# A change to a kernel

A Trainium2 kernel in raw Bass. Each change is traced through the code before it is run; then its result is given, and at the end why.

## The inputs

From the reference program:

~~~python
D_MODEL = 1024
BATCH = 1
SEQ = 512
DEPTH = 1
DEC_BATCH = 1
DEC_SEQ = 1024
PAST_LEN = 128
D_MIX = D_MODEL
A_WIDTH = D_MIX // 2
B_WIDTH = D_MIX - A_WIDTH
CHUNK = 128
A_HEADS = 4
A_HEAD_DIM = A_WIDTH // A_HEADS
POOL_WINDOWS = (2, 4, 8, 16)
B_GROUPS = len(POOL_WINDOWS)
B_GROUP_DIM = B_WIDTH // B_GROUPS
N_GROUPS = 4
EXPERTS_PER_GROUP = 8
N_EXPERTS = N_GROUPS * EXPERTS_PER_GROUP
TOP_K = 2
D_EXPERT = D_MODEL // 2
ROW_BLOCK = 128
N_MOD = 6
LN_EPS = 1e-5
ALPHA = (2.0 * DEPTH) ** 0.25
BETA = (8.0 * DEPTH) ** -0.25
kernel_name = "hybrid_sgu_pool_hmoe_encoder"
_drawn_inputs = setup_inputs
def setup_inputs(seed: int = 0) -> dict:
    key = jax.random.key(seed)
    ks = jax.random.split(key, 26)
    L = DEPTH
    def nrm(k, shape, s):
        return jax.random.normal(k, shape, jnp.float32) * s
    return {
        "x_prompt": nrm(ks[0], (BATCH, SEQ, D_MODEL), 1.0),
        "x_sample": nrm(ks[1], (DEC_BATCH, DEC_SEQ, D_MODEL), 1.0),
        "c_prompt": nrm(ks[2], (BATCH, D_MODEL), 1.0),
        "c_sample": nrm(ks[3], (DEC_BATCH, D_MODEL), 1.0),
        "w_ada": nrm(ks[4], (L, D_MODEL, N_MOD * D_MODEL), D_MODEL ** -0.5),
        "b_ada": nrm(ks[5], (L, N_MOD * D_MODEL), 0.02),
        "w_in": nrm(ks[6], (L, D_MODEL, 2 * A_WIDTH + B_WIDTH), D_MODEL ** -0.5),
        "v_norm_g": 1.0 + nrm(ks[7], (L, A_WIDTH), 0.02),
        "v_norm_b": nrm(ks[8], (L, A_WIDTH), 0.02),
        "w_spatial": nrm(ks[9], (L, A_HEADS, CHUNK, CHUNK), CHUNK ** -0.5),
        "b_spatial": 1.0 + nrm(ks[10], (L, A_HEADS, CHUNK), 0.1),
        "w_pool": nrm(ks[11], (L, B_GROUPS, B_GROUP_DIM, B_GROUP_DIM), B_GROUP_DIM ** -0.5),
        "pool_scale": 1.0 + nrm(ks[12], (L, B_WIDTH), 0.1),
        "w_out": nrm(ks[13], (L, D_MIX, D_MODEL), BETA * D_MIX ** -0.5),
        "ln1_g": 1.0 + nrm(ks[14], (L, D_MODEL), 0.02),
        "ln1_b": nrm(ks[15], (L, D_MODEL), 0.02),
        "w_route_group": nrm(ks[16], (L, D_MODEL, N_GROUPS), D_MODEL ** -0.5),
        "b_route_group": nrm(ks[17], (L, N_GROUPS), 0.01),
        "w_route_expert": nrm(ks[18], (L, D_MODEL, N_EXPERTS), D_MODEL ** -0.5),
        "b_route_expert": nrm(ks[19], (L, N_GROUPS, EXPERTS_PER_GROUP), 0.01),
        "w_gate_up": nrm(ks[20], (L, N_EXPERTS, D_MODEL, 2 * D_EXPERT), D_MODEL ** -0.5),
        "w_down": nrm(ks[21], (L, N_EXPERTS, D_EXPERT, D_MODEL), BETA * D_EXPERT ** -0.5),
        "ln2_g": 1.0 + nrm(ks[22], (L, D_MODEL), 0.02),
        "ln2_b": nrm(ks[23], (L, D_MODEL), 0.02),
    }
def setup_inputs(seed=0):
    import zlib
    import numpy as np
    out = dict(_drawn_inputs(seed))
    spreads = {}
    factors = {'v_norm_g': 5.944,
     'v_norm_b': 8.0,
     'b_route_group': 20.694,
     'b_route_expert': 13.566,
     'ln2_g': 7.961,
     'ln2_b': 8.214,
     'b_spatial': 3.036,
     'pool_scale': 2.76}
    for name, (base, spread) in spreads.items():
        noise = np.random.default_rng([zlib.crc32(name.encode()), seed]).standard_normal(out[name].shape)
        drawn = base * np.exp(spread * noise) if base else spread * noise
        out[name] = __import__('jax').numpy.asarray(drawn.astype(out[name].dtype))
    for name, factor in factors.items():
        out[name] = (out[name] * factor).astype(out[name].dtype)
    return out
~~~

## The kernel

This version passes the check below. Parts that the changes do not touch are left out, as marked.

~~~python
from contextlib import ExitStack
import concourse.bass as bass
from concourse import mybir
F32 = mybir.dt.float32
F32R = mybir.dt.float32r
I32 = mybir.dt.int32
ACT = mybir.ActivationFunctionType
ALU = mybir.AluOpType
AX = mybir.AxisListType
P = 128
D = 1024
KD = D // P
SEQS = (512, 1024)
T = sum(SEQS)
NT = T // P
SEQ_TILES = ((0, SEQS[0] // P), (SEQS[0] // P, NT))
# ... lines 17 to 21 left out
NE = NG * EPG
DE = D // 2
KE = DE // P
NMOD = 6
EPS = 1e-5
ALPHA = 2.0 ** 0.25
PAIRS = 2 * T
MAXBLK = (PAIRS + NE * P) // P
TAB = MAXBLK + 2
NO_ROW = 4096.0
# ... lines 32 to 37 stand in the diff
        self.eng, self.sem, self.carrier, self.base, self.n = eng, sem, carrier, 0, 0
    def done(self, ins):
        ins.then_inc(self.sem, 1)
        self.n += 1
    def sync(self):
        self.eng.wait_ge(self.sem, self.base + self.n)
    def sync_apart(self):
        self.sync()
        self.eng.sem_inc(self.carrier, 1)
# ... lines 47 to 53 left out
def encoder(nc, ins, outs):
    ctx = ExitStack()
    with ctx:
        names = []
        def sem(name):
            names.append(name)
            return ctx.enter_context(nc.semaphore(name))
        base = (nc.sbuf_base + 63) // 64 * 64
        top = nc.sbuf_usable_end
        class Region:
            def __init__(self, start):
                self.at = start
            def take(self, name, shape, dt=F32):
                n = 4
                for s in shape[1:]:
                    n *= s
                t = nc.alloc_sbuf_tensor_at(name, list(shape), dt, offset=self.at)
                self.at += (n + 31) // 32 * 32
                assert self.at <= top, (name, self.at - top)
                return t
        KB = 1024
        W0 = base
        Z0 = W0 + 96 * KB
        C0 = Z0 + 48 * KB
        r = Region(W0)
        win_h = r.take("win_h", [P, KD, 3 * AW], F32R)
        win_l = r.take("win_l", [P, KD, 3 * AW], F32R)
        r = Region(W0)
        wout_h = r.take("wout_h", [P, KD, D], F32R)
# ... lines 83 to 95 stand in the diff
        r = Region(Z0)
        z2T = r.take("z2T", [P, NT, KD, P])
# ... lines 98 to 115 stand in the diff
        band_next = r.take("band_next", [P, len(WINDOWS), P])
        w_spT = r.take("w_spT", [P, HEADS, P])
# ... lines 118 to 122 left out
        B0 = r.at
# ... lines 124 to 132 left out
        p_old = r.take("p_old", [P, AW])
        pooledT = r.take("pooledT", [P, len(WINDOWS), P])
# ... lines 135 to 140 stand in the diff
        c_in = r.take("c_in", [2 * KD, P])
        c_act = r.take("c_act", [2 * KD, P])
        cT = r.take("cT", [P, 2 * KD])
        r = Region(C1)
# ... lines 145 to 148 left out
        h2 = r.take("h2", [P, D])
# ... lines 150 to 181 left out
        before = r.take("before", [P, NT + 1, NE])
# ... lines 183 to 192 left out
        blk_f = r.take("blk_f", [P, 2, NT])
# ... lines 194 to 200 stand in the diff
        act_s = r.take("act_s", [P, DE])
        act_a = r.take("act_a", [P, DE])
        aT_h = r.take("aT_h", [P, KE, P], F32R)
        aT_l = r.take("aT_l", [P, KE, P], F32R)
        y_sb = r.take("y_sb", [P, D])
# ... lines 206 to 217 stand in the diff
        ln2_g = r.take("ln2_gb", [P, D])
# ... lines 219 to 222 left out
        nmr2 = [r.take(f"nmr2_{s}", [P, 1]) for s in range(2)]
# ... lines 224 to 229 stand in the diff
        def x_rows(q, t):
            return x_in[q][bass.ds((t - SEQ_TILES[q][0]) * P, P), :]
# ... lines 232 to 236 left out
        w_gu = ins["w_gate_up"][0].rearrange("e (k p) n -> e p k n", p=P)
        w_dn = ins["w_down"][0].rearrange("e (k p) n -> e p k n", p=P)
        S = {n: sem(n) for n in (
# ... lines 240 to 242 left out
            " mod1_loaded x_loaded h_ready xT_made hT_h_made hT_l_made v_made v_gelu v_stats v_rs"
# ... lines 244 to 266 stand in the diff
            sp.dma_start(c_in[0:KD, :], ins["c_prompt"].rearrange("a (k p) -> (a k) p", p=P)).then_inc(S["c_loaded"], 16)
# ... lines 268 to 270 left out
            for j in range(N_ADA):
                for kk in range(KD // CH):
                    if n >= 3:
                        sp.wait_ge(ada_used, n - 2)
                    sp.dma_start(ada[n % 3][:], w_ada[:, kk * CH:(kk + 1) * CH, j * SILU_N:(j + 1) * SILU_N]).then_inc(ada_loaded[n % 3], 16)
                    n += 1
                if j == 0:
                    for dst, src in ((vg[:], bcast(ins["v_norm_g"], AW)), (vb[:], bcast(ins["v_norm_b"], AW)),
# ... lines 279 to 283 left out
                        sp.dma_start(dst, src).then_inc(S["small_loaded"], 16)
# ... lines 285 to 309 left out
            for k in range(KD):
                if k >= 4:
                    sp.wait_ge(S["wout_l_made"], k - 3)
# ... lines 313 to 323 left out
            def second(t, q, first=False):
                if not first:
                    sp.wait_ge(S["res_ready"], t)
                sp.dma_start(xr[:], x_rows(q, t)).then_inc(S["xr_loaded"], 16)
# ... lines 328 to 333 stand in the diff
                store_h2(t - 1)
# ... lines 335 to 337 left out
            with sp.Fori(5, NT) as t:
# ... lines 339 to 397 stand in the diff
            st.done(pool.memset(ident[:], 0.0))
            st.sync()
            nc.gpsimd.affine_select(out=ident[:], in_=ident[:], compare_op=ALU.not_equal, fill=1.0, base=0,
                                    pattern=[[-1, P]], channel_multiplier=1).then_inc(S["ident_made"], 1)
            st.done(pool.memset(half_neg[:], -0.5))
# ... lines 403 to 405 left out
            for g, w in enumerate(WINDOWS):
# ... lines 407 to 413 left out
            def modulate(t):
# ... lines 415 to 425 left out
                nc.gpsimd.tensor_tensor(xs[:], xs[:], sh1[:], ALU.add).then_inc(S["h_ready"], 1)
            def v_power(t):
                pool.wait_ge(S["v_stats"], t + 1)
                nc.gpsimd.tensor_tensor(v_rstd[:], v_mv[:, 1:2], half_neg[:], ALU.pow).then_inc(S["v_rs"], 1)
# ... lines 430 to 441 left out
            def second(t):
                pool.wait_ge(S["var_ready"], t + 1)
                nc.gpsimd.tensor_tensor(rstd[:], mv[:, 1:2], half_neg[:], ALU.pow).then_inc(S["rstd_ready"], 1)
                pool.wait_ge(S["x1_ready"], t + 1)
                if not (isinstance(t, int) and t == 0):
                    pool.wait_ge(S["h2_stored"], 16 * t)
                    pool.wait_ge(S["h2T_made"], t)
                st.done(nc.gpsimd.tensor_tensor(h2[:], x1[:, t, :] if isinstance(t, int) else x1[:, bass.ds(t, 1), :].rearrange("p a n -> p (a n)"), sc2b[:], ALU.mult))
                st.sync()
                nc.gpsimd.tensor_tensor(h2[:], h2[:], sh2b[:], ALU.add).then_inc(S["h2_ready"], 1)
# ... lines 452 to 467 left out
            pool.wait_ge(S["h2_stored"], 16 * NT)
# ... lines 469 to 485 left out
            n_blocks = pool.value_load(block_n[0:1, 0:1], min_val=NE, max_val=MAXBLK)
            last_block = pool.value_load(block_n[0:1, 1:2], min_val=NE - 1, max_val=MAXBLK - 1)
            def gather(i, first=False):
# ... lines 489 to 491 left out
                nc.gpsimd.tensor_copy(g_idx[:], table_i[:, 0, bass.ds(i, 1)]).then_inc(S["idx_ready"], 1)
                pool.wait_ge(S["idx_ready"], i + 1)
                pool.sem_inc(S["pool_carrier"], 1)
                nc.gpsimd.indirect_dma_start(out=xg[:], out_offset=None, in_=h2_d,
                                             in_offset=bass.IndirectOffsetOnAxis(ap=g_idx[:, 0:1], axis=0)).then_inc(S["gathered"], 16)
            def scatter(i):
                pool.wait_ge(S["y_ready"], i)
                pool.wait_ge(S["y_scattered"], 16 * i)
                nc.gpsimd.tensor_copy(s_idx[:], table_i[:, 1, bass.ds(i, 1)]).then_inc(S["y_idx"], 1)
                nc.gpsimd.tensor_copy(s_w[:], table[:, 2, bass.ds(i, 1)]).then_inc(S["y_idx"], 1)
                pool.wait_ge(S["y_idx"], 2 * i + 2)
                pool.wait_ge(S["y_ready"], i + 1)
                pool.sem_inc(S["pool_carrier"], 1)
# ... lines 505 to 514 left out
            pool.sem_inc(S["pool_carrier"], 1)
            def f_power(t, s):
                pool.wait_ge(S["f_var"], t + 1)
                nc.gpsimd.tensor_tensor(rstd2[s][:], mv2[s][:, 1:2], half_neg[:], ALU.pow).then_inc(S["f_rstd"], 1)
            def f_add(i, s):
                pool.wait_ge(S["f_gained"], 2 * i + s + 1)
                if not isinstance(i, int):
                    pool.wait_ge(S[f"f_stored_{s}"], 16 * i)
                nc.gpsimd.tensor_tensor(fin[s][:], r2[s][:], ln2_b[:], ALU.add).then_inc(S["f_ready"], 1)
# ... lines 524 to 533 left out
            for s in range(2):
                pool.wait_ge(S["f_gained"], NT - 1 + s)
                pool.wait_ge(S[f"f_stored_{s}"], 16 * (NT // 2 - 1))
                nc.gpsimd.tensor_tensor(fin[s][:], r2[s][:], ln2_b[:], ALU.add).then_inc(S["f_ready"], 1)
        @block.scalar
        def _(act):
# ... lines 540 to 542 left out
            nc.scalar.activation(cT[:], ps[0][:, 0:2 * KD], ACT.Copy).then_inc(S["cT_copied"], 1)
            act.wait_ge(S["wspT_made"], 1)
            nc.scalar.activation(w_spT[:], ps[1][:].rearrange("p (h q) -> p h q", h=HEADS), ACT.Copy).then_inc(S["wspT_copied"], 1)
            for k in range(KD):
                act.wait_ge(win_loaded[k], 16)
                nc.scalar.activation(win_h[:, k, :], win_raw[k % 2][:], ACT.Copy).then_inc(S["win_h_made"], 1)
# ... lines 549 to 555 left out
            def z_tile(t, s, nxt, prev):
# ... lines 557 to 571 left out
                nc.scalar.activation(p_sb[s][:], ps[4][:], ACT.Copy).then_inc(S["p_copied"], 1)
            def copy_aT(t):
                act.wait_ge(S["aT_made"], t + 1)
                dst = z2T[:, t, 0:4, :] if isinstance(t, int) else z2T[:, bass.ds(t, 1), 0:4, :].rearrange("p a k m -> p (a k) m")
                nc.scalar.activation(dst, ps[6][:].rearrange("p (k m) -> p k m", k=4), ACT.Copy).then_inc(S["aT_copied"], 1)
# ... lines 577 to 585 left out
            for k in range(KD):
                act.wait_ge(wout_loaded[k], 16)
                nc.scalar.activation(wout_h[:, k, :], wout_raw[k % 4][:], ACT.Copy).then_inc(S["wout_h_made"], 1)
            act.wait_ge(S["b_copied"], NT)
            def high_z(t, s):
                if not (isinstance(t, int) and t < 2):
                    act.wait_ge(S["mix_made"], t - 1)
                src = z2T[:, t, :, :] if isinstance(t, int) else z2T[:, bass.ds(t, 1), :, :].rearrange("p a k m -> p (a k) m")
                nc.scalar.activation(z2_h[s][:], src, ACT.Copy).then_inc(S["z2_h_made"], 1)
            def normalise(t):
                act.wait_ge(S["shift_ready"], t + 1)
                nc.scalar.activation(res[:], res[:], ACT.Identity, scale=rstd[:, 0:1], bias=nmr[:, 0:1]).then_inc(S["res_normed"], 1)
            def copy_h2T(t):
                act.wait_ge(S["h2T_made"], t + 1)
# ... lines 600 to 603 left out
                last.then_inc(S["h2T_copied"], 1)
# ... lines 605 to 611 left out
            with act.Fori(1, NT // 2 - 1) as i:
# ... lines 613 to 620 left out
            act.wait_ge(S["g_shifted"], 1)
# ... lines 622 to 637 stand in the diff
                    act.wait_ge(S["act_ready"], i)
                nc.scalar.activation(act_s[:], ps[0][:], ACT.Silu).then_inc(S["silu_made"], 1)
            def high_aT(i):
                act.wait_ge(S["aT_e_made"], i + 1)
                nc.scalar.activation(aT_h[:], ps[4][:].rearrange("p (k m) -> p k m", k=KE), ACT.Copy).then_inc(S["aT_h_made"], 1)
            def high_xT(i):
                act.wait_ge(S["xgT_made"], i + 1)
                for b in range(2):
                    last = nc.scalar.activation(xT_h[:, 4 * b:4 * b + 4, :], ps[2 + b][:].rearrange("p (k m) -> p k m", k=4), ACT.Copy)
                last.then_inc(S["xT_h_made"], 1)
            def weigh(i):
                act.wait_ge(S["dn_used"], 2 * i + 2)
                act.wait_ge(S["y_idx"], 2 * i + 2)
                act.wait_ge(S["y_scattered"], 16 * i)
# ... lines 652 to 658 stand in the diff
            for c in range(2):
                high_dn(0, c)
            n_blocks = act.value_load(block_n[0:1, 0:1], min_val=NE, max_val=MAXBLK)
            last_block = act.value_load(block_n[0:1, 1:2], min_val=NE - 1, max_val=MAXBLK - 1)
            def expert_of(i):
                return act.value_load(block_e[0:1, bass.ds(i, 1)], min_val=0, max_val=NE - 1)
            high_xT(0)
            def expert_block(i, first=False):
# ... lines 667 to 682 stand in the diff
                expert_block(i)
            weigh(last_block)
# ... lines 685 to 693 stand in the diff
            nv = nc.vector
            dve.wait_ge(S["consts_made"], 1)
            for g, w in enumerate(WINDOWS):
                h = w // 2
                st.done(nv.tensor_scalar(bands[:, 0, g, :], band_prev[:, 0, :], float(h), float(w), ALU.add, ALU.min))
                st.done(nv.tensor_scalar(bands[:, 2, g, :], band_prev[:, 0, :], -1.0, float(P + h), ALU.mult, ALU.add))
# ... lines 700 to 716 left out
            for j in range(N_ADA):
                dve.wait_ge(ada_used, (j + 1) * KD // CH)
                c = slice(j * SILU_N, (j + 1) * SILU_N)
                nv.tensor_tensor(mod[:, c], ps[2 + j % 2][0:2, :], b_ada_sb[:, c], ALU.add).then_inc(S["mod_row"], 1)
            for k in range(KD):
                dve.wait_ge(S["win_h_made"], k + 1)
                nv.tensor_tensor(win_l[:, k, :], win_raw[k % 2][:], win_h[:, k, :].bitcast(F32), ALU.subtract).then_inc(S["win_l_made"], 1)
# ... lines 724 to 731 left out
            def b_out(t):
                dve.wait_ge(S["b_made"], t + 1)
                dst = z2T[:, t, 4:8, :] if isinstance(t, int) else z2T[:, bass.ds(t, 1), 4:8, :].rearrange("p a k m -> p (a k) m")
                nv.tensor_tensor(dst, ps[6][:].rearrange("p (k m) -> p k m", k=4),
                                 pool_s[:, :, None].to_broadcast([P, 4, P]), ALU.mult).then_inc(S["b_copied"], 1)
# ... lines 737 to 740 left out
                nv.tensor_copy(pooledT[:], ps[7][:].rearrange("p (g m) -> p g m", g=4)).then_inc(S["pooled_copied"], 1)
            def z_tile(t, s, nxt, b2, pl):
# ... lines 743 to 750 left out
                nv.tensor_scalar(v_mv[:, 1:2], v_mv[:, 1:2], EPS, None, ALU.add).then_inc(S["v_stats"], 1)
# ... lines 752 to 756 left out
                nv.tensor_tensor(v_sb[:], v_sb[:], vb[:], ALU.add).then_inc(S["v_normed"], 1)
# ... lines 758 to 784 left out
            for k in range(KD):
                dve.wait_ge(S["wout_h_made"], k + 1)
                nv.tensor_tensor(wout_l[:, k, :], wout_raw[k % 4][:], wout_h[:, k, :].bitcast(F32), ALU.subtract).then_inc(S["wout_l_made"], 1)
            def low_z(t, s):
                dve.wait_ge(S["z2_h_made"], t + 1)
                src = z2T[:, t, :, :] if isinstance(t, int) else z2T[:, bass.ds(t, 1), :, :].rearrange("p a k m -> p (a k) m")
                nv.tensor_tensor(z2_l[s][:], src, z2_h[s][:].bitcast(F32), ALU.subtract).then_inc(S["z2_l_made"], 1)
            def second(t, s):
                dve.wait_ge(S["mix_made"], t + 1)
                if not (isinstance(t, int) and t == 0):
                    dve.wait_ge(S["x1_ready"], t)
# ... lines 796 to 800 left out
                nv.scalar_tensor_tensor(res[:], xr[:], ALPHA, res[:], ALU.mult, ALU.add).then_inc(S["res_ready"], 1)
# ... lines 802 to 807 left out
                nv.tensor_scalar(mv[:, 1:2], mv[:, 1:2], EPS, None, ALU.add).then_inc(S["var_ready"], 1)
                dve.wait_ge(S["rstd_ready"], t + 1)
                nv.scalar_tensor_tensor(nmr[:], mv[:, 0:1], -1.0, rstd[:], ALU.mult, ALU.mult).then_inc(S["shift_ready"], 1)
# ... lines 811 to 815 left out
                nv.tensor_tensor(dst, res[:], ln_b[:], ALU.add).then_inc(S["x1_ready"], 1)
# ... lines 817 to 855 left out
            nv.tensor_tensor(g_a[:], G, gmax[:, :, None].to_broadcast([P, NT, NG]), ALU.subtract).then_inc(S["g_shifted"], 1)
# ... lines 857 to 865 left out
            nv.tensor_tensor(both[:], oh[0][:], oh[1][:], ALU.add).then_inc(S["sel_ready"], 1)
            nv.tensor_tensor(v2[:], v2[:], v1[:], ALU.subtract).then_inc(S["top_diff"], 1)
# ... lines 868 to 901 left out
            nv.tensor_copy(block_e[:], eid_f[:]).then_inc(S["eid_ready"], 1)
# ... lines 903 to 925 left out
            with dve.Fori(1, NT) as i:
# ... lines 927 to 931 left out
            step(nv.tensor_scalar(table[:, 1, :], table[:, 1, :], NO_ROW, None, ALU.add))
# ... lines 933 to 942 stand in the diff
                    dve.wait_ge(S["aT_e_made"], i)
                nv.tensor_tensor(act_a[:], ps[1][:], act_s[:], ALU.mult).then_inc(S["act_ready"], 1)
            def low_aT(i):
                dve.wait_ge(S["aT_h_made"], i + 1)
                nv.tensor_tensor(aT_l[:], ps[4][:].rearrange("p (k m) -> p k m", k=KE), aT_h[:].bitcast(F32), ALU.subtract).then_inc(S["aT_l_made"], 1)
            def low_xT(i):
                dve.wait_ge(S["xT_h_made"], i + 1)
                for b in range(2):
                    last = nv.tensor_tensor(xT_l[:, 4 * b:4 * b + 4, :], ps[2 + b][:].rearrange("p (k m) -> p k m", k=4),
                                            xT_h[:, 4 * b:4 * b + 4, :].bitcast(F32), ALU.subtract)
                last.then_inc(S["xT_l_made"], 1)
            n_blocks = dve.value_load(block_n[0:1, 0:1], min_val=NE, max_val=MAXBLK)
            def expert_of(i):
                return dve.value_load(block_e[0:1, bass.ds(i, 1)], min_val=0, max_val=NE - 1)
# ... lines 957 to 961 left out
            def expert_block(i, first=False):
                e, e_next = expert_of(i), expert_of(i + 1)
# ... lines 964 to 975 left out
            expert_block(0, first=True)
            with dve.Fori(1, n_blocks) as i:
                expert_block(i)
            dve.wait_ge(S["last_loaded"], 64)
            def f_sum(i, s, q):
                t = 2 * i + s
                dve.wait_ge(S["y_summed"], t + 1)
                if not (isinstance(i, int) and i == 0):
                    dve.wait_ge(S["f_ready"], t - 1)
                for b in range(2):
# ... lines 986 to 993 stand in the diff
                st.sync_apart()
                st.done(nv.bn_aggr(mv2[s][:], stat2[:].rearrange("p a b -> p (a b)")))
                st.sync()
                nv.tensor_scalar(mv2[s][:, 1:2], mv2[s][:, 1:2], EPS, None, ALU.add).then_inc(S["f_var"], 1)
            def f_gain(t, s):
                dve.wait_ge(S["f_scaled"], t + 1)
                nv.tensor_tensor(r2[s][:], r2[s][:], ln2_g[:], ALU.mult).then_inc(S["f_gained"], 1)
            def f_offset(t, s):
                dve.wait_ge(S["f_rstd"], t + 1)
                nv.scalar_tensor_tensor(nmr2[s][:], mv2[s][:, 0:1], -1.0, rstd2[s][:], ALU.mult, ALU.mult).then_inc(S["f_shift"], 1)
# ... lines 1004 to 1018 left out
        def _(pe):
            mm = nc.tensor.matmul
            def three(out, lh, ll, rh, rl, start, stop):
                mm(out, lh, rh, start=start, stop=False)
                mm(out, lh, rl, start=False, stop=False)
                return mm(out, ll, rh, start=False, stop=stop)
            pe.wait_ge(S["ident_made"], 1)
            pe.wait_ge(S["c_silu"], 1)
            nc.tensor.transpose(ps[0][:, 0:2 * KD], c_act[:], ident[0:2 * KD, 0:2 * KD]).then_inc(S["cT_made"], 1)
# ... lines 1028 to 1124 left out
            with pe.Fori(3, NT // 2 - 1) as i:
# ... lines 1126 to 1128 left out
            z_tile(NT - 1, 1, False, True, True)
            w_pool_mm(NT - 2)
# ... lines 1131 to 1137 stand in the diff
                if first:
                    for k in range(KD):
                        pe.wait_ge(S["wout_l_made"], k + 1)
                        for b in range(2):
                            c = slice(512 * b, 512 * (b + 1))
# ... lines 1143 to 1159 stand in the diff
                    pe.wait_ge(S["logit_read"], t)
                for k in range(KD):
                    last = mm(ps[6][:, 0:NG + NE], h2T[:, k, :], router_w[:, k, :], start=k == 0, stop=k == KD - 1)
                last.then_inc(S["logit_made"], 1)
            pe.wait_ge(S["b_copied"], NT)
# ... lines 1165 to 1177 stand in the diff
                route(t)
# ... lines 1179 to 1192 left out
            def x_transposes(i):
# ... lines 1194 to 1196 left out
                for k in range(KD):
                    last = nc.tensor.transpose(ps[2 + k // 4][:, (k % 4) * P:(k % 4 + 1) * P], xg[:, k * P:(k + 1) * P], ident[:])
                last.then_inc(S["xgT_made"], 1)
            def gate_up(i, e):
                pe.wait_ge(S["xT_l_made"], i + 1)
                if not (isinstance(i, int) and i == 0):
# ... lines 1203 to 1213 stand in the diff
                if not (isinstance(i, int) and i == 0):
                    pe.wait_ge(S["aT_l_made"], i)
                for k in range(KE):
                    last = nc.tensor.transpose(ps[4][:, k * P:(k + 1) * P], act_a[:, k * P:(k + 1) * P], ident[:])
                last.then_inc(S["aT_e_made"], 1)
            def down(i, e):
                pe.wait_ge(S["aT_l_made"], i + 1)
# ... lines 1221 to 1231 stand in the diff
            n_blocks = pe.value_load(block_n[0:1, 0:1], min_val=NE, max_val=MAXBLK)
            last_block = pe.value_load(block_n[0:1, 1:2], min_val=NE - 1, max_val=MAXBLK - 1)
            def expert_of(i):
                return pe.value_load(block_e[0:1, bass.ds(i, 1)], min_val=0, max_val=NE - 1)
# ... lines 1236 to 1239 left out
            with pe.Fori(1, n_blocks) as i:
                e_before, e = expert_of(i - 1), expert_of(i)
# ... lines 1242 to 1246 left out
            yl = [S["y_loaded_0"], S["y_loaded_1"]]
            def y_sum(i, s):
                t = 2 * i + s
                pe.wait_ge(yl[s], 32 * (i + 1))
                if not (isinstance(i, int) and i == 0):
                    pe.wait_ge(S["f_taken"], t - 1)
# ... lines 1253 to 1256 left out
                last.then_inc(S["y_summed"], 1)
# ... lines 1258 to 1266 left out
def kernel(**inputs):
# ... lines 1268 to 1272 left out
    for name in INPUTS:
        a = np.ascontiguousarray(inputs[name])
        arrays[f"in_{name}"] = a
        ins[name] = nc.dram_tensor(f"in_{name}", a.shape, mybir.dt.from_np(a.dtype), kind="ExternalInput").ap()
# ... lines 1277 to 1280 left out
~~~

## The check

Each version is built for the chip and then run in the instruction-level simulator with its race detector on. The run must end, and the outputs must be finite and agree with the reference within bounds. A version can fail by a data race, a semaphore race, a deadlock, NaN or inf, wrong values, a read of memory that it has not written, or a refusal by the build. The simulator fills memory that was never written with NaN and refuses most reads of bytes that still belong to an earlier tile.

## Change 1, to the kernel above

~~~diff
--- before.py
+++ after.py
@@ -32,6 +32,8 @@
 FAR = 1e30
 SILU_N = 512
 CH = 4
+GU_SLOTS = 7
+DN_SLOTS = 4
 N_ADA = NMOD * D // SILU_N
 class Steps:
     def __init__(self, eng, sem, carrier):
@@ -83,13 +85,12 @@
         wout_l = r.take("wout_l", [P, KD, D], F32R)
         wout_raw = [r.take(f"wout_raw{s}", [P, D]) for s in range(4)]
         r = Region(W0)
-        gu_h, gu_l = [], []
-        for c in range(4):
-            gu_h.append(r.take(f"gu_h{c}", [P, 2, D], F32R))
-            gu_l.append(r.take(f"gu_l{c}", [P, 2, D], F32R))
-        raw_g = [r.take(f"raw_g{s}", [P, 2, D]) for s in range(2)]
-        raw_d = [r.take(f"raw_d{s}", [P, 2, D]) for s in range(2)]
-        assert r.at <= Z0
+        gu_raw = r.take("gu_raw", [P, GU_SLOTS, 2, D])
+        gu_h = r.take("gu_h", [P, GU_SLOTS, 2, D], F32R)
+        dn_raw = r.take("dn_raw", [P, DN_SLOTS, 2, D])
+        assert r.at <= C0
+        gu_l = Region(W0).take("gu_l", [P, GU_SLOTS, 2, D], F32R)
+        dn_l = Region(W0 + 2 * GU_SLOTS * 2 * D * 4).take("dn_l", [P, DN_SLOTS, 2, D], F32R)
         r = Region(Z0)
         ada = [r.take(f"ada{s}", [P, CH, SILU_N]) for s in range(3)]
         b_ada_sb = r.take("b_ada_sb", [2, NMOD * D])
@@ -98,18 +99,19 @@
         r = Region(Z0)
         x1 = r.take("x1", [P, NT, D])
         r = Region(C0)
-        ident = r.take("ident", [P, P])
         router_w = r.take("router_w", [P, KD, NG + NE])
         router_b = r.take("router_b", [P, NG + NE])
-        half_neg = r.take("half_neg", [P, 1])
         C1 = r.at
-        TOP0 = top // 32 * 32 - 3328
+        TOP0 = top // 32 * 32 - 3744
         r = Region(TOP0)
         logits = r.take("logits", [P, NT, NG + NE])
         table = r.take("table", [P, 3, TAB])
         table_i = r.take("table_i", [P, 2, TAB], I32)
         block_e = r.take("block_e", [1, TAB], I32)
         block_n = r.take("block_n", [1, 2], I32)
+        KEPT0 = r.at
+        ident = r.take("ident", [P, P])
+        half_neg = r.take("half_neg", [P, 1])
         r = Region(C1)
         bands = r.take("bands", [P, 3, len(WINDOWS), P])
         band_prev = r.take("band_prev", [P, len(WINDOWS), P])
@@ -135,6 +137,7 @@
         v_stat = r.take("v_stat", [P, 6])
         v_mv = r.take("v_mv", [P, 2])
         v_rstd = r.take("v_rstd", [P, 1])
+        assert r.at <= KEPT0
         r = Region(B0)
         mod = r.take("mod", [2, NMOD * D])
         win_raw = [r.take(f"win_raw{s}", [P, 3 * AW]) for s in range(2)]
@@ -194,7 +197,8 @@
         in_f = r.take("in_f", [P, 2, NT])
         pick_r = [r.take(f"pick_r{s}", [P, P]) for s in range(2)]
         pick_b = [r.take(f"pick_b{s}", [P, 3, TAB]) for s in range(2)]
-        r = Region(C1)
+        r = Region(C0)
+        dn_h = r.take("dn_h", [P, DN_SLOTS, 2, D], F32R)
         xg = r.take("xg", [P, D])
         xT_h = r.take("xT_h", [P, KD, P], F32R)
         xT_l = r.take("xT_l", [P, KD, P], F32R)
@@ -206,12 +210,11 @@
         g_idx = r.take("g_idx", [P, 1], I32)
         s_idx = r.take("s_idx", [P, 1], I32)
         s_w = r.take("s_w", [P, 1])
-        dn_h = [r.take(f"dn_h{c}", [P, 2, D], F32R) for c in range(2)]
-        dn_l = [r.take(f"dn_l{c}", [P, 2, D], F32R) for c in range(2)]
         assert r.at <= TOP0
         r = Region(W0)
         y0 = [r.take(f"y0_{s}", [P, D]) for s in range(2)]
         y1 = [r.take(f"y1_{s}", [P, D]) for s in range(2)]
+        x1t = [r.take(f"x1t{s}", [P, D]) for s in range(2)]
         r2 = [r.take(f"r2_{s}", [P, D]) for s in range(2)]
         fin = [r.take(f"fin{s}", [P, D]) for s in range(2)]
         g2b = [r.take(f"g2b{q}", [P, D]) for q in range(2)]
@@ -224,6 +227,7 @@
         ps = [ctx.enter_context(nc.psum_tensor(f"bank{b}", [P, 512], F32)) for b in range(8)]
         mod_d = nc.dram_tensor("mod_rows", (2, NMOD * D), F32).ap()
         h2_d = nc.dram_tensor("h2_rows", (T, D), F32).ap()
+        x1_d = nc.dram_tensor("x1_rows", (T, D), F32).ap()
         y_d = nc.dram_tensor("y_rows", (PAIRS, D), F32).ap()
         x_in = (ins["x_prompt"][0], ins["x_sample"][0])
         y_out = (outs[0][0], outs[1][0])
@@ -244,23 +248,29 @@
             " v_normed u_made u_gelu p_made p_kept p_copied s_made a_ready aT_made aT_copied pooled"
             " pooled_copied b_made b_copied"
             " mod2_loaded xr_loaded wout_h_made wout_l_made z2_h_made z2_l_made mix_made res_normed"
-            " res_ready var_ready rstd_ready shift_ready x1_ready h2_ready h2_stored h2T_made h2T_copied"
+            " res_ready var_ready rstd_ready shift_ready x1_ready x1_stored h2_ready h2_stored h2T_made h2T_copied"
             " logit_made logit_read mod2_used"
             " rt_consts g_shifted g_exp top_diff top_exp sel_ready ranks_made pick_ready pick_used"
             " tab_made tab_ready eid_ready"
             " idx_ready gathered xgT_made xT_h_made xT_l_made gu_split_h gu_split_l dn_split_h"
             " dn_split_l gu_used dn_used silu_made act_ready aT_e_made aT_h_made aT_l_made y_ready"
             " y_idx y_scattered"
-            " last_loaded y_loaded_0 y_loaded_1 y_summed f_taken f_var f_rstd f_shift f_gained f_ready"
+            " last_loaded y_loaded_0 y_loaded_1 x1_loaded_0 x1_loaded_1 y_summed f_taken f_var f_rstd f_shift f_gained f_ready"
             " f_stored_0 f_stored_1"
-            " f_scaled dve_steps pool_steps dve_carrier pool_carrier"
+            " f_scaled dve_steps pool_steps dve_carrier pool_carrier sp_carrier"
         ).split()}
         ada_loaded = [sem(f"ada_loaded{s}") for s in range(3)]
         ada_used = sem("ada_used")
         win_loaded = [sem(f"win_loaded{k}") for k in range(KD)]
         wout_loaded = [sem(f"wout_loaded{k}") for k in range(KD)]
-        raw_g_loaded = [sem(f"raw_g_loaded{s}") for s in range(2)]
-        raw_d_loaded = [sem(f"raw_d_loaded{s}") for s in range(2)]
+        gu_loaded = [sem(f"gu_loaded{c}") for c in range(4)]
+        dn_loaded = [sem(f"dn_loaded{c}") for c in range(2)]
+        def gu_slot(buf, e, c):
+            n = (4 * e + c) % GU_SLOTS
+            return buf[:, n, :, :] if isinstance(n, int) else buf[:, bass.ds(n, 1), :, :].rearrange("p a k n -> p (a k) n")
+        def dn_slot(buf, e, c):
+            n = (2 * e + c) % DN_SLOTS
+            return buf[:, n, :, :] if isinstance(n, int) else buf[:, bass.ds(n, 1), :, :].rearrange("p a k n -> p (a k) n")
         block = ctx.enter_context(nc.Block())
         @block.sync
         def _(sp):
@@ -328,6 +338,8 @@
             def store_h2(t):
                 sp.wait_ge(S["h2_ready"], t + 1)
                 sp.dma_start(h2_d[bass.ds(t * P, P), :], h2[:]).then_inc(S["h2_stored"], 16)
+                xt = x1[:, t, :] if isinstance(t, int) else x1[:, bass.ds(t, 1), :].rearrange("p a n -> p (a n)")
+                sp.dma_start(x1_d[bass.ds(t * P, P), :], xt).then_inc(S["x1_stored"], 16)
             second(0, 0, first=True)
             with sp.Fori(1, 4) as t:
                 second(t, 0)
@@ -339,59 +351,71 @@
                 second(t, 1)
                 store_h2(t - 1)
             store_h2(NT - 1)
-            def load_gu(e, c, wait=True):
-                if wait:
-                    sp.wait_ge(S["gu_split_l"], 4 * e + c - 1)
-                sp.dma_start(raw_g[c % 2][:], w_gu[e, :, 2 * c:2 * c + 2, :]).then_inc(raw_g_loaded[c % 2], 16)
-            def load_dn(e, c, wait=True):
-                if wait:
-                    sp.wait_ge(S["dn_split_l"], 2 * e + c - 1)
-                sp.dma_start(raw_d[c][:], w_dn[e, :, 2 * c:2 * c + 2, :]).then_inc(raw_d_loaded[c], 16)
-            sp.wait_ge(S["wout_l_made"], KD)
-            for c in range(2):
-                load_gu(0, c, wait=False)
-            for c in range(2):
-                load_dn(0, c, wait=False)
-            for c in (2, 3):
-                load_gu(0, c)
-            for c in range(4):
-                load_gu(1, c)
-            with sp.Fori(1, NE - 1) as e:
-                for c in range(2):
-                    load_dn(e, c)
-                for c in range(4):
-                    load_gu(e + 1, c)
-            for c in range(2):
-                load_dn(NE - 1, c)
+            def load_gu(e, c):
+                if not (isinstance(e, int) and e == 0):
+                    sp.wait_ge(gu_loaded[c], 16 * e)
+                if not isinstance(e, int):
+                    sp.sem_inc(S["sp_carrier"], 1)
+                src = w_gu[e, :, 2 * c:2 * c + 2, :] if isinstance(e, int) else w_gu[bass.ds(e, 1), :, 2 * c:2 * c + 2, :].rearrange("a p k n -> p (a k) n")
+                sp.dma_start(gu_slot(gu_raw, e, c), src).then_inc(gu_loaded[c], 16)
+            def load_dn(e, c):
+                if not (isinstance(e, int) and e == 0):
+                    sp.wait_ge(dn_loaded[c], 16 * e)
+                if not isinstance(e, int):
+                    sp.sem_inc(S["sp_carrier"], 1)
+                src = w_dn[e, :, 2 * c:2 * c + 2, :] if isinstance(e, int) else w_dn[bass.ds(e, 1), :, 2 * c:2 * c + 2, :].rearrange("a p k n -> p (a k) n")
+                sp.dma_start(dn_slot(dn_raw, e, c), src).then_inc(dn_loaded[c], 16)
+            sp.wait_ge(S["mix_made"], NT)
+            sp.wait_ge(S["x1_stored"], 16 * NT)
+            for n in range(GU_SLOTS):
+                load_gu(n // 4, n % 4)
+            for n in range(DN_SLOTS):
+                load_dn(n // 2, n % 2)
             sp.wait_ge(S["eid_ready"], 1)
             n_blocks = sp.value_load(block_n[0:1, 0:1], min_val=NE, max_val=MAXBLK)
+            def expert_of(i):
+                return sp.value_load(block_e[0:1, bass.ds(i, 1)], min_val=0, max_val=NE - 1)
+            def refill(i, first=False):
+                e, e_next = expert_of(i), expert_of(i + 1)
+                with sp.If(e < e_next):
+                    sp.wait_ge(S["gu_used"], 4 * i + 1)
+                    sp.sem_inc(S["sp_carrier"], 1)
+                    load_gu(e_next, 3)
+                    with sp.If(e_next < NE - 1):
+                        for c in range(3):
+                            sp.wait_ge(S["gu_used"], 4 * i + c + 2)
+                            sp.sem_inc(S["sp_carrier"], 1)
+                            load_gu((e_next + 1).with_bounds(min_val=0, max_val=NE - 1), c)
+                if not first:
+                    with sp.If(expert_of(i - 1) < e):
+                        with sp.If(e < NE - 1):
+                            for c in range(2):
+                                sp.wait_ge(S["dn_used"], 2 * i + c - 1)
+                                sp.sem_inc(S["sp_carrier"], 1)
+                                load_dn((e + 1).with_bounds(min_val=0, max_val=NE - 1), c)
+            refill(0, first=True)
+            with sp.Fori(1, n_blocks) as i:
+                refill(i)
             sp.wait_ge(S["y_ready"], n_blocks)
             for dst, src in ((g2b[0], mod_d[0:1, 5 * D:6 * D]), (g2b[1], mod_d[1:2, 5 * D:6 * D]),
                              (ln2_g, ins["ln2_g"]), (ln2_b, ins["ln2_b"])):
                 sp.dma_start(dst[:], bcast(src, D)).then_inc(S["last_loaded"], 16)
+            def load_x1(t, s):
+                sp.dma_start(x1t[s][:], x1_d[bass.ds(t * P, P), :]).then_inc(S[f"x1_loaded_{s}"], 16)
+            def load_y(t, s):
+                sp.dma_start(y0[s][:], y_d[bass.ds(t * P, P), :]).then_inc(S[f"y_loaded_{s}"], 16)
+                sp.dma_start(y1[s][:], y_d[bass.ds(T + t * P, P), :]).then_inc(S[f"y_loaded_{s}"], 16)
+            load_x1(0, 0)
+            load_x1(1, 1)
             sp.wait_ge(S["y_scattered"], n_blocks * 16)
-            yl = [S["y_loaded_0"], S["y_loaded_1"]]
-            def load_y(t, s):
-                sp.dma_start(y0[s][:], y_d[bass.ds(t * P, P), :]).then_inc(yl[s], 16)
-                sp.dma_start(y1[s][:], y_d[bass.ds(T + t * P, P), :]).then_inc(yl[s], 16)
-            def next_y(t, s):
-                sp.wait_ge(S["y_summed"], t - 1)
-                load_y(t, s)
-            def store_y(t, s, q):
-                sp.wait_ge(S["f_ready"], t + 1)
-                sp.dma_start(y_out[q][bass.ds((t - SEQ_TILES[q][0]) * P, P), :], fin[s][:]).then_inc(S[f"f_stored_{s}"], 16)
             load_y(0, 0)
             load_y(1, 1)
-            for q, (lo, hi) in enumerate(SEQ_TILES):
-                last = hi if hi < NT else NT - 2
-                with sp.Fori(lo // 2, last // 2) as i:
-                    for s in range(2):
-                        next_y(2 * i + s + 2, s)
-                        store_y(2 * i + s, s, q)
-            for s in range(2):
-                store_y(NT - 2 + s, s, 1)
-            for s in range(2):
-                sp.wait_ge(S[f"f_stored_{s}"], 16 * NT // 2)
+            with sp.Fori(1, NT // 2) as i:
+                for s in range(2):
+                    sp.wait_ge(S["y_summed"], 2 * i + s - 1)
+                    load_y(2 * i + s, s)
+                    sp.wait_ge(S["f_taken"], 2 * i + s - 1)
+                    load_x1(2 * i + s, s)
         @block.gpsimd
         def _(pool):
             st = Steps(pool, S["pool_steps"], S["pool_carrier"])
@@ -622,16 +646,12 @@
             nc.scalar.activation(g_a[:], g_a[:], ACT.Exp).then_inc(S["g_exp"], 1)
             act.wait_ge(S["top_diff"], 1)
             nc.scalar.activation(ex[:], v2[:], ACT.Exp).then_inc(S["top_exp"], 1)
-            def high_gu(e, c, i=None):
-                act.wait_ge(raw_g_loaded[c % 2], 16 * (2 * e + c // 2 + 1))
-                if i is not None:
-                    act.wait_ge(S["gu_used"], 4 * i + c + 1)
-                nc.scalar.activation(gu_h[c][:], raw_g[c % 2][:], ACT.Copy).then_inc(S["gu_split_h"], 1)
-            def high_dn(e, c, i=None):
-                act.wait_ge(raw_d_loaded[c], 16 * (e + 1))
-                if i is not None:
-                    act.wait_ge(S["dn_used"], 2 * i + c - 1)
-                nc.scalar.activation(dn_h[c][:], raw_d[c][:], ACT.Copy).then_inc(S["dn_split_h"], 1)
+            def high_gu(e, c):
+                act.wait_ge(gu_loaded[c], 16 * (e + 1))
+                nc.scalar.activation(gu_slot(gu_h, e, c), gu_slot(gu_raw, e, c), ACT.Copy).then_inc(S["gu_split_h"], 1)
+            def high_dn(e, c):
+                act.wait_ge(dn_loaded[c], 16 * (e + 1))
+                nc.scalar.activation(dn_slot(dn_h, e, c), dn_slot(dn_raw, e, c), ACT.Copy).then_inc(S["dn_split_h"], 1)
             def silu(i):
                 act.wait_ge(S["gu_used"], 4 * i + 4)
                 if not (isinstance(i, int) and i == 0):
@@ -652,7 +672,6 @@
                 for b in range(2):
                     last = nc.scalar.activation(y_sb[:, 512 * b:512 * (b + 1)], ps[5 + b][:], ACT.Copy, scale=s_w[:, 0:1])
                 last.then_inc(S["y_ready"], 1)
-            act.wait_ge(S["mix_made"], NT)
             for c in range(4):
                 high_gu(0, c)
             act.wait_ge(S["tab_ready"], 1)
@@ -667,16 +686,16 @@
                 e, e_next = expert_of(i), expert_of(i + 1)
                 with act.If(e < e_next):
                     for c in range(3):
-                        high_gu(e_next, c, i)
+                        high_gu(e_next, c)
                 silu(i)
                 high_xT(i + 1)
                 with act.If(e < e_next):
-                    high_gu(e_next, 3, i)
+                    high_gu(e_next, 3)
                 if not first:
                     weigh(i - 1)
                     with act.If(expert_of(i - 1) < e):
                         for c in range(2):
-                            high_dn(e, c, i)
+                            high_dn(e, c)
                 high_aT(i)
             expert_block(0, first=True)
             with act.Fori(1, n_blocks) as i:
@@ -685,9 +704,21 @@
             def f_norm(t, s):
                 act.wait_ge(S["f_shift"], t + 1)
                 nc.scalar.activation(r2[s][:], r2[s][:], ACT.Identity, scale=rstd2[s][:, 0:1], bias=nmr2[s][:, 0:1]).then_inc(S["f_scaled"], 1)
-            with act.Fori(0, NT // 2) as i:
-                for s in range(2):
-                    f_norm(2 * i + s, s)
+            def store_y(t, s, q):
+                act.wait_ge(S["f_ready"], t + 1)
+                nc.scalar.dma_start(y_out[q][bass.ds((t - SEQ_TILES[q][0]) * P, P), :], fin[s][:]).then_inc(S[f"f_stored_{s}"], 16)
+            f_norm(0, 0)
+            f_norm(1, 1)
+            for q, (lo, hi) in enumerate(SEQ_TILES):
+                last = hi if hi < NT else NT - 2
+                with act.Fori(lo // 2, last // 2) as i:
+                    for s in range(2):
+                        store_y(2 * i + s, s, q)
+                        f_norm(2 * i + s + 2, s)
+            for s in range(2):
+                store_y(NT - 2 + s, s, 1)
+            for s in range(2):
+                act.wait_ge(S[f"f_stored_{s}"], 16 * NT // 2)
         @block.vector
         def _(dve):
             st = Steps(dve, S["dve_steps"], S["dve_carrier"])
@@ -933,10 +964,10 @@
             nv.tensor_copy(table_i[:, 1, :], table[:, 1, :]).then_inc(S["tab_ready"], 1)
             def low_gu(e, c):
                 dve.wait_ge(S["gu_split_h"], 4 * e + c + 1)
-                nv.tensor_tensor(gu_l[c][:], raw_g[c % 2][:], gu_h[c][:].bitcast(F32), ALU.subtract).then_inc(S["gu_split_l"], 1)
+                nv.tensor_tensor(gu_slot(gu_l, e, c), gu_slot(gu_raw, e, c), gu_slot(gu_h, e, c).bitcast(F32), ALU.subtract).then_inc(S["gu_split_l"], 1)
             def low_dn(e, c):
                 dve.wait_ge(S["dn_split_h"], 2 * e + c + 1)
-                nv.tensor_tensor(dn_l[c][:], raw_d[c][:], dn_h[c][:].bitcast(F32), ALU.subtract).then_inc(S["dn_split_l"], 1)
+                nv.tensor_tensor(dn_slot(dn_l, e, c), dn_slot(dn_raw, e, c), dn_slot(dn_h, e, c).bitcast(F32), ALU.subtract).then_inc(S["dn_split_l"], 1)
             def gate(i):
                 dve.wait_ge(S["silu_made"], i + 1)
                 if not (isinstance(i, int) and i == 0):
@@ -986,8 +1017,8 @@
                     c = slice(512 * b, 512 * (b + 1))
                     st.done(nv.tensor_tensor(r2[s][:, c], ps[2 * s + b][:], g2b[q][:, c], ALU.mult))
                 st.sync()
-                xt = x1[:, t, :] if isinstance(t, int) else x1[:, bass.ds(t, 1), :].rearrange("p a n -> p (a n)")
-                nv.scalar_tensor_tensor(r2[s][:], xt, ALPHA, r2[s][:], ALU.mult, ALU.add).then_inc(S["f_taken"], 1)
+                dve.wait_ge(S[f"x1_loaded_{s}"], 16 * (i + 1))
+                nv.scalar_tensor_tensor(r2[s][:], x1t[s][:], ALPHA, r2[s][:], ALU.mult, ALU.add).then_inc(S["f_taken"], 1)
                 dve.wait_ge(S["f_taken"], t + 1)
                 for b in range(2):
                     st.done(nv.bn_stats(stat2[:, b, :], r2[s][:, 512 * b:512 * (b + 1)]))
@@ -1131,7 +1162,14 @@
             a_transposes(NT - 1)
             pool_mm(NT - 1, 1, *last_t, prev_src=p_sb[0])
             w_pool_mm(NT - 1)
-            def mix(t, s, first=False):
+            def h2_transposes(t):
+                pe.wait_ge(S["h2_ready"], t + 1)
+                if not (isinstance(t, int) and t == 0):
+                    pe.wait_ge(S["h2T_copied"], t)
+                for k in range(KD):
+                    last = nc.tensor.transpose(ps[4 + k // 4][:, (k % 4) * P:(k % 4 + 1) * P], h2[:, k * P:(k + 1) * P], ident[:])
+                last.then_inc(S["h2T_made"], 1)
+            def mix(t, s, first=False, back=False):
                 pe.wait_ge(S["z2_l_made"], t + 1)
                 if not (isinstance(t, int) and t < 2):
                     pe.wait_ge(S["res_ready"], t - 1)
@@ -1143,17 +1181,12 @@
                             last = three(ps[2 * s + b][:], z2_h[s][:, k, :], z2_l[s][:, k, :], wout_h[:, k, c], wout_l[:, k, c], k == 0, k == KD - 1)
                 else:
                     for b in range(2):
+                        if back and b == 1:
+                            h2_transposes(t - 2)
                         c = slice(512 * b, 512 * (b + 1))
                         for k in range(KD):
                             last = three(ps[2 * s + b][:], z2_h[s][:, k, :], z2_l[s][:, k, :], wout_h[:, k, c], wout_l[:, k, c], k == 0, k == KD - 1)
                 last.then_inc(S["mix_made"], 1)
-            def h2_transposes(t):
-                pe.wait_ge(S["h2_ready"], t + 1)
-                if not (isinstance(t, int) and t == 0):
-                    pe.wait_ge(S["h2T_copied"], t)
-                for k in range(KD):
-                    last = nc.tensor.transpose(ps[4 + k // 4][:, (k % 4) * P:(k % 4 + 1) * P], h2[:, k * P:(k + 1) * P], ident[:])
-                last.then_inc(S["h2T_made"], 1)
             def route(t):
                 pe.wait_ge(S["h2T_copied"], t + 1)
                 if not (isinstance(t, int) and t == 0):
@@ -1165,13 +1198,11 @@
             mix(0, 0, first=True)
             mix(1, 1)
             for t in (2, 3):
-                mix(t, t - 2)
-                h2_transposes(t - 2)
+                mix(t, t - 2, back=True)
                 route(t - 2)
             with pe.Fori(2, NT // 2) as i:
                 for s in range(2):
-                    mix(2 * i + s, s)
-                    h2_transposes(2 * i + s - 2)
+                    mix(2 * i + s, s, back=True)
                     route(2 * i + s - 2)
             for t in (NT - 2, NT - 1):
                 h2_transposes(t)
@@ -1203,11 +1234,12 @@
                     pe.wait_ge(S["act_ready"], i)
                 for c in range(4):
                     pe.wait_ge(S["gu_split_l"], 4 * e + c + 1)
+                    w_h, w_l = gu_slot(gu_h, e, c), gu_slot(gu_l, e, c)
                     for b in range(2):
                         n = slice(512 * b, 512 * (b + 1))
                         for k in range(2):
                             kk = 2 * c + k
-                            last = three(ps[b][:], xT_h[:, kk, :], xT_l[:, kk, :], gu_h[c][:, k, n], gu_l[c][:, k, n], kk == 0, kk == KD - 1)
+                            last = three(ps[b][:], xT_h[:, kk, :], xT_l[:, kk, :], w_h[:, k, n], w_l[:, k, n], kk == 0, kk == KD - 1)
                     last.then_inc(S["gu_used"], 1)
             def a_transposes_e(i):
                 pe.wait_ge(S["act_ready"], i + 1)
@@ -1221,11 +1253,12 @@
                 pe.wait_ge(S["y_ready"], i)
                 for c in range(2):
                     pe.wait_ge(S["dn_split_l"], 2 * e + c + 1)
+                    w_h, w_l = dn_slot(dn_h, e, c), dn_slot(dn_l, e, c)
                     for b in range(2):
                         n = slice(512 * b, 512 * (b + 1))
                         for k in range(2):
                             kk = 2 * c + k
-                            last = three(ps[5 + b][:], aT_h[:, kk, :], aT_l[:, kk, :], dn_h[c][:, k, n], dn_l[c][:, k, n], kk == 0, kk == KE - 1)
+                            last = three(ps[5 + b][:], aT_h[:, kk, :], aT_l[:, kk, :], w_h[:, k, n], w_l[:, k, n], kk == 0, kk == KE - 1)
                     last.then_inc(S["dn_used"], 1)
             pe.wait_ge(S["tab_ready"], 1)
             pe.wait_ge(S["eid_ready"], 1)
~~~

### Trace

1. The hunks in order.
   - Constants `GU_SLOTS = 7` and `DN_SLOTS = 4`.
   - W0 layout: `gu_raw`, `gu_h`, `dn_raw`, with `gu_l` and `dn_l` aliasing the raw buffers.
   - `ident` and `half_neg` move above the tables; `TOP0` drops by 416.
   - `dn_h` now starts at C0; `x1t` is added to the last region.
   - `x1_d` in DRAM, with `x1_stored` and `x1_loaded_0/1`; new semaphores `sp_carrier`, `gu_loaded`, `dn_loaded`.
   - SP: x1 stores, slot loads, `refill`, x1 and y loads.
   - ACT: slot splits lose their `gu_used`/`dn_used` waits; output stores move to ACT.
   - DVE: slot subtracts; `f_sum` reads `x1t`.
   - PE: `h2_transposes(t - 2)` moves between the halves of `mix(t)`; weights come from slots.

2. Space. `gu_raw` is 7·2·1024·4 = 57344 bytes and `gu_h` the same; `dn_raw` is 32768. The sum is 147456 = 144 KiB, and C0 = W0 + 96 KiB + 48 KiB, so `r.at <= C0` holds exactly. `dn_l` starts at W0 + 114688, which is `dn_raw`'s start. At the top: logits 1728, table 704, table_i 480, block_e 256, block_n 32, ident 512, half_neg 32, in all 3744. That equals the new constant.

3. Can the moved `ident` be overwritten by a C1 or B0 region? C1 falls by 512 + 32 = 544 bytes. Every such region ended at or below `top` before, so it now ends at or below `top//32*32 - 544`, which is KEPT0. Regions bounded by the old TOP0 fall 544 while TOP0 falls 416. The expert region keeps its total (32 KiB of `dn_h` plus `dn_l` became 32 KiB of `dn_h`) and starts lower, at C0. It closes.

4. First loads. With the splits into `gu_h` they cover wout_h, wout_l, wout_raw and x1. SP waits `mix_made` NT, and PE's first mix waited for each `wout_l_made`, so the dropped `wout_l_made` wait is covered. x1 tiles occupy W0+96..144 KiB. `gu_h` (56..112 KiB) covers tiles 0..3 and `dn_raw` tiles 4..11. Is a reader of x1 still active? Pool reads x1 before `h2_ready`; each x1 store follows `h2_ready`; SP waits `x1_stored` 16·12 = 192, the full count of all stores. The Trainium skill states that only the full increment means the data has landed, and this is the full sum. ACT's `gu_h` writes follow `gu_loaded`, hence that wait, so ACT's removed `mix_made` wait is also covered.

5. gu slots. The initial seven loads are (0,0..3) and (1,0..2) in slots 0..6. `refill(0)` at a change 0→1: `gu_used >= 1`, then (1,3) into 7 % 7 = 0, the slot of (0,0). Then (2,c) goes into slots 1..3 after `gu_used >= c + 2`, which are (0,1..3). In general 4e+7 replaces 4e, and 4e+8+c replaces 4e+1+c, in the last block i of expert e, with waits 4i+1 and 4i+c+2. If expert 0 has several blocks, e equals e_next until its last block, so no slot is replaced early. The guard `e_next < NE - 1` stops at expert 31. `load_gu` waits `gu_loaded[c] >= 16e`, so each semaphore carries one load at a time.

6. Without the old `gu_used` wait, can ACT overwrite `gu_h` while PE reads it? ACT waits `gu_loaded[c] >= 16(e+1)`; that load was issued after the matching `gu_used`. The order PE → SP → DMA → ACT holds. DVE then writes `gu_l` over `gu_raw` after `gu_split_h`. Its output exactly coincides with in0, element by element. The Trainium skill warns of partial overlap in 2-port modes, but a two-input `tensor_tensor` has no such mode and the overlap is total. PE waits `gu_split_l` before reading.

7. dn slots. Experts 0 and 1 fill slots 0..3. At the first block of e, `load_dn(e+1, c)` goes into slot (2e+2+c) % 4, that of (e-1,c). Block i-1 chunk c gives `dn_used` = 2(i-1)+c+1 = 2i+c-1, the value waited for. For e = 1 this loads expert 2; for e = 30 it loads 31; e = 31 is excluded. `dn_h` is written by ACT after `tab_ready`, when the router weights below it are finished with. The initial `dn_h` slots 2, 3 need no earlier reader.

8. Deadlock in experts? ACT in block i first wants (e_next,0..2), loaded at the previous change, then after `silu(i)` wants (e_next,3), needing only `gu_used` 4i+1. `refill(i)`'s dn wait concerns block i-1, whose `weigh(i - 1)` ACT runs within block i. PE's `gate_up(i+1)` needs chunks issued in refill(i) before that dn wait. Thus SP never holds back a load needed for its own release.

9. PE reorder. `mix(t)` half 0 uses bank 2s and half 1 uses 2s+1; transposes use 4 and 5, and the group in bank 2s is closed first. `h2_ready` t-1 depends on `second(t-2)`, needing `mix_made` t-1, already made. Does anything on that path wait for mix(t)? `high_z(t)` waits for mix(t-2) only. A `high_z(t+2)` ahead of `normalise(t-2)` would close a cycle; the ACT and DVE loop orders are partly left out, and no printed line shows it. Routes still follow in the same relative order.

10. Last phase. x1 loads for tile t wait `f_taken >= t-1`, so tile t-2 in that slot is taken. `f_sum` waits `x1_loaded_s >= 16(i+1)`, one load per slot and trip. First loads follow `y_ready` n_blocks, after all weight reads, and all loaded chunks have been consumed. x1_d reads come after SP's `x1_stored` wait. y loads are unchanged in count, 32(i+1).

11. ACT stores. It runs norms 0, 1, then store t, norm t+2. Can norm t+2 be needed before store t? `f_sum(t+2)` waits `f_ready >= t+1`, so tile t's `f_add` precedes it anyway. Trips: i = 0..1 store 0..3 and norm 2..5; i = 2..4 store 4..9 and norm 6..11; the tail stores 10, 11. Each `f_stored_s` reaches 96 = `16 * NT // 2`. Pool's `f_add(i, s)` waits 16i, with i stores behind it.

12. Operands. Slots are selected on a free dimension; `gu_h` and `gu_l` remain F32R and are written as such. ACT may issue an ordinary DMA from SBUF. Run-time `% 7` and `with_bounds` rest on the builder, on which the Trainium skill does not say; no printed line makes them illegal.

13. Weighing. No fault followed from any step. The riskiest access is the reload of a slot whose split lost its own `gu_used` wait; `sp.wait_ge(S["gu_used"], 4 * i + c + 2)`, together with `act.wait_ge(gu_loaded[c], 16 * (e + 1))`, closes it. The remaining doubt is run-time modulo arithmetic, registers on SP and the left-out loop orders. The forecast is a pass.

Verdict before the run: it passes the check (chance of passing: 77 in 100).

### Result

The version passed the check.

## Why change 1 passed

A near version failed with a data race:

~~~text
RaceCondition: Single-core race (core 0)
READ(ident_70) without proper synchronization with prior op WRITE(pooledT_99) which is DVE instruction #80, but this READ is only synchronized with DVE instructions through #75.
Prior Instruction I-1973 : DVE TensorCopy wait:S[pooled]>=1 out=[dt.float32@pooledT_99_set:[[512, 128], [1, 512]]] in=[dt.float32@bank7_set:[[512, 128], [1, 512]]]  update:S[pooled_copied]++1
[cut]
~~~

From that version to this one:

~~~diff
--- before.py
+++ after.py
@@ -103,8 +103,6 @@
         router_b = r.take("router_b", [P, NG + NE])
         C1 = r.at
-        TOP0 = top // 32 * 32 - 3904
+        TOP0 = top // 32 * 32 - 3744
         r = Region(TOP0)
-        ident = r.take("ident", [P, P])
-        half_neg = r.take("half_neg", [P, 1])
         logits = r.take("logits", [P, NT, NG + NE])
         table = r.take("table", [P, 3, TAB])
@@ -112,4 +110,7 @@
         block_e = r.take("block_e", [1, TAB], I32)
         block_n = r.take("block_n", [1, 2], I32)
+        KEPT0 = r.at
+        ident = r.take("ident", [P, P])
+        half_neg = r.take("half_neg", [P, 1])
         r = Region(C1)
         bands = r.take("bands", [P, 3, len(WINDOWS), P])
@@ -137,4 +138,5 @@
         v_mv = r.take("v_mv", [P, 2])
         v_rstd = r.take("v_rstd", [P, 1])
+        assert r.at <= KEPT0
         r = Region(B0)
         mod = r.take("mod", [2, NMOD * D])
~~~

The easiest place to break is the shared top of SBUF. `ident` stays live from the first phase through the expert blocks, while the first-phase region starting at C1 runs up past TOP0. The near version took `ident` first at `top // 32 * 32 - 3904`, so it held the 512 bytes from 3904 to 3392 below the top. Its message names a READ of `ident` and the DVE write of `pooledT`, which is `nv.tensor_copy(pooledT[:], ...)`, unordered. The reader's instruction is cut; likely a PE transpose.

Here the tables come first: 1728 + 704 + 480 + 256 + 32 = 3200 bytes from 3744 below the top. `KEPT0 = r.at` is therefore 544 below it, and `ident` (512) plus `half_neg` (32) fill the rest. `assert r.at <= KEPT0`, after `v_rstd`, stops the build if the region that ends there reaches `ident`.

The tables may still share bytes with the first phase. PE's routing matmuls, which write PSUM and whose results go to `logits`, stand behind `pe.wait_ge(S["b_copied"], NT)`, so that sharing is likely ordered; the lines that first write the tables are left out. The rule, from the code and the message: a tile live across phases needs bytes that no phase's region writes while they are still to be read.

The slot reloads hold by `gu_used` before the load and `gu_loaded` before the split.

On a chip. No chip run of this version is shown, and a pass in the simulator leaves that open.

The trace in hindsight. Step 3 decided it: C1 falls by 512 + 32 = 544, so a region that ended by the top now ends by KEPT0, which rules out the overlap the near version's message reports. Steps 5 to 7 close the slot reloads; recounted, (0,c+1) is released at `gu_used` 4i+c+2 and (e-1,c) at `dn_used` 2i+c-1, as waited. Step 11's counts also hold: six stores per slot, 96. 

Step 13 ranked the slot reload as riskiest and passed over the `ident` placement, though step 3 had closed it. Step 9 rested on left-out ACT and DVE loop orders, and step 12 on the builder's run-time `% 7`; the pass settles both for the simulator.

To carry over. When a change moves a long-lived tile into space that earlier phases reuse, work out the end of each region that can reach it and compare it with the tile's start, separately from the tiles that are first written only after that phase.
